# A change to a kernel

A Trainium2 kernel in Tile for eight cores. Each change is traced through the code before it is run; then its result is given, and at the end why.

## The inputs

From the reference program:

~~~python
D_MODEL = 1024
BATCH = 1
SEQ = 256
DEPTH = 2
GRID_W = 64
CTX_LEN = 256
N_HEADS = D_MODEL // 128
HEAD_DIM = 64
V_DIM = 2 * HEAD_DIM
QK_WIDTH = N_HEADS * 2 * HEAD_DIM
V_WIDTH = N_HEADS * V_DIM
F_GROUPS = 4
F_WIDTH = D_MODEL // 2
F_GROUP_DIM = F_WIDTH // F_GROUPS
IN_WIDTH = 2 * QK_WIDTH + V_WIDTH + F_WIDTH
Q_BLOCK = 128
ROPE_THETA = 10000.0
ROPE_AXIS_DIM = HEAD_DIM // 2
ROPE_HALF = ROPE_AXIS_DIM // 2
ATTN_SCALE = HEAD_DIM ** -0.5
N_EXPERTS = 16
N_GROUPS = 4
EXPERTS_PER_GROUP = N_EXPERTS // N_GROUPS
TOP_K = 2
D_EXPERT = D_MODEL // 2
EPS = 1e-6
kernel_name = "hybrid_diffattn_fourier_groupmoe_dit"
_drawn_inputs = setup_float32
def setup_float32(seed: int = 0) -> dict:
    key = jax.random.key(0)
    ks = jax.random.split(key, 24)
    f32 = jnp.float32
    L, D = DEPTH, D_MODEL
    nrm = lambda k, shape, s: jax.random.normal(k, shape, f32) * s
    return {
        "x": nrm(ks[0], (BATCH, SEQ, D), 1.0),
        "c": nrm(ks[1], (BATCH, D), 1.0),
        "ctx": nrm(ks[2], (BATCH, CTX_LEN, D), 1.0),
        "c_ctx": nrm(ks[3], (D,), 1.0),
        "w_ada": nrm(ks[4], (L, D, 6 * D), 0.5 * D ** -0.5),
        "b_ada": nrm(ks[5], (L, 6 * D), 0.02),
        "g_norm1": 1.0 + nrm(ks[6], (L, D), 0.02),
        "w_in": nrm(ks[7], (L, D, IN_WIDTH), D ** -0.5),
        "lam_qk": nrm(ks[8], (L, 4, HEAD_DIM), 0.1),
        "g_subln": 1.0 + nrm(ks[9], (L, V_DIM), 0.02),
        "w_attn_out": nrm(ks[10], (L, V_WIDTH, D), V_WIDTH ** -0.5),
        "w_four_out": nrm(ks[11], (L, F_WIDTH, D), F_WIDTH ** -0.5),
        "w_gate": nrm(ks[12], (L, D, 2 * D), D ** -0.5),
        "b_gate": nrm(ks[13], (L, 2 * D), 0.02),
        "w_out": nrm(ks[14], (L, D, D), D ** -0.5),
        "g_norm2": 1.0 + nrm(ks[15], (L, D), 0.02),
        "w_router": nrm(ks[16], (D, N_EXPERTS), D ** -0.5),
        "b_router": nrm(ks[17], (N_EXPERTS,), 0.01),
        "w_e_gate": nrm(ks[18], (L, N_EXPERTS, D, D_EXPERT), D ** -0.5),
        "w_e_up": nrm(ks[19], (L, N_EXPERTS, D, D_EXPERT), D ** -0.5),
        "w_e_down": nrm(ks[20], (L, N_EXPERTS, D_EXPERT, D), D_EXPERT ** -0.5),
        "g_final": 1.0 + nrm(ks[21], (D,), 0.02),
    }
def setup_float32(seed=0):
    import zlib
    import numpy as np
    out = dict(_drawn_inputs(seed))
    spreads = {}
    factors = {'g_norm1': 4.028, 'lam_qk': 3.019, 'g_subln': 3.098, 'b_gate': 4.179, 'g_final': 2.75}
    for name, (base, spread) in spreads.items():
        noise = np.random.default_rng([zlib.crc32(name.encode()), seed]).standard_normal(out[name].shape)
        drawn = base * np.exp(spread * noise) if base else spread * noise
        out[name] = __import__('jax').numpy.asarray(drawn.astype(out[name].dtype))
    for name, factor in factors.items():
        out[name] = (out[name] * factor).astype(out[name].dtype)
    return out
def setup_inputs():
    return {k: jnp.asarray(v).astype(jnp.bfloat16) for k, v in setup_float32(0).items()}
~~~

## The kernel

This version passes the check below. Parts that the changes do not touch are left out, as marked.

~~~python
import math
import numpy as np
import concourse.bass as bass
import concourse.tile as tile
from concourse import mybir
bf = mybir.dt.bfloat16
f32 = mybir.dt.float32
hp = mybir.dt.float16
ALU = mybir.AluOpType
ACT = mybir.ActivationFunctionType
AX = mybir.AxisListType
G = [list(range(8))]
R8 = ("core_a", "core_b", "hbm")
EPS = 1e-6
CAPS = (128, 96)
def input_shard_spec():
    return {
        "c": (None, R8),
        "x": (None, None, R8),
        "ctx": (None, None, R8),
        "g_norm1": (None, R8),
        "g_norm2": (None, R8),
# ... lines 23 to 33 left out
def host_tables():
# ... lines 35 to 37 left out
    C = np.zeros((128, 256), np.float32)
    S = np.zeros((128, 256), np.float32)
# ... lines 40 to 44 left out
        S[p] = np.sin(ang[:, ax, i]) * (-1.0 if half == 0 else 1.0)
# ... lines 46 to 49 left out
    CF, SF = np.cos(th) / math.sqrt(128), np.sin(th) / math.sqrt(128)
# ... lines 51 to 54 left out
    CL, SL = (np.cos(ph) / 16).astype(np.float32), (-np.sin(ph) / 16).astype(np.float32)
    L = np.stack([CL.reshape(2, 128, 256), SL.reshape(2, 128, 256)], 0).transpose(2, 1, 0, 3)
# ... lines 57 to 68 left out
def kernel(tc, ins, outs):
    nc = tc.nc
    import ml_dtypes
    C, S, perm, dft, L, tri, tie, iot, iotcol = host_tables()
# ... lines 73 to 78 left out
    t_c32 = nc.inline_tensor(np.ascontiguousarray(c32), name="tables32")
    pid = nc.sync.partition_id()
    gpid = nc.gpsimd.partition_id()
    own = bass.ds(pid * 128, 128)
    gown = bass.ds(gpid * 128, 128)
    with (
        tc.tile_pool(name="w", bufs=1) as W,
        tc.tile_pool(name="act", bufs=1) as A,
        tc.tile_pool(name="tmp", bufs=2) as T,
        tc.psum_pool(name="ps", bufs=1) as PS,
    ):
        def mm(shape, dt=f32):
            return PS.tile(shape, dt, name="mm", tag="mm", bufs=6)
        def tp(shape, dt=hp):
            return PS.tile(shape, dt, name="tp", tag="tp", bufs=2)
        def big(shape, nm, dt=hp):
            return A.tile(shape, dt, name=nm, tag="big", bufs=2)
        def t1(shape, nm, dt=hp):
            return T.tile(shape, dt, name=nm, tag="t1", bufs=4)
        def t2(shape, nm, dt=f32):
            return T.tile(shape, dt, name=nm, tag="t2", bufs=3)
        V, SC, GP, PE = nc.vector, nc.scalar, nc.gpsimd, nc.tensor
        cT = A.tile([128, 2], bf, name="cT")
        nc.sync.dma_start(out=cT[:, 0:1], in_=ins["c_ctx"].rearrange("(p o) -> p o", o=1))
        nc.sync.dma_start(out=cT[:, 1:2], in_=ins["c"].rearrange("o p -> p o"))
        xs = A.tile([128, 4, 128], bf, name="xs")
        ident = A.tile([128, 128], bf, name="ident")
        gn1 = A.tile([128, 2], bf, name="gn1")
        nc.scalar.dma_start(out=xs[:, 0:2, :], in_=ins["ctx"][0].rearrange("(t p) d -> p t d", p=128))
        nc.scalar.dma_start(out=xs[:, 2:4, :], in_=ins["x"][0].rearrange("(t p) d -> p t d", p=128))
        wada = [W.tile([128, 6144], bf, name="wada0", tag="wada")]
        nc.sync.dma_start(out=wada[0][:, 0:2048], in_=ins["w_ada"][0, :, 0:2048])
        nc.sync.dma_start(out=ident[:], in_=t_id[:])
        nc.scalar.dma_start(out=gn1[:], in_=ins["g_norm1"].rearrange("l p -> p l"))
        win = [W.tile([128, 8, 512], bf, name="win0", tag="win")]
        wgt = [W.tile([128, 8, 256], bf, name="wgt0", tag="wgt")]
        wao = [W.tile([128, 8, 128], bf, name=f"wao{l}") for l in range(2)]
        w4 = [W.tile([128, 8, 128], bf, name=f"w4{l}") for l in range(2)]
        wo = [W.tile([128, 8, 128], bf, name=f"wo{l}") for l in range(2)]
        weg = [W.tile([128, 2, 8, 512], bf, name=f"weg{l}", tag="weg", bufs=1) for l in range(1)]
        weu = [W.tile([128, 2, 8, 512], bf, name=f"weu{l}", tag="weu", bufs=1) for l in range(1)]
        wed = [W.tile([128, 2, 4, 1024], bf, name=f"wed{l}", tag="wed", bufs=1) for l in range(1)]
        def load_in(l, D, part=("qk", "vf")):
            src = ins["w_in"][l].rearrange("(k p) n -> p k n", p=128)
            if "qk" in part:
                for j in (1, 0):
                    D(win[l][:, :, j * 128:(j + 1) * 128], src[:, :, bass.ds(pid * 128 + j * 1024, 128)])
            if "vf" in part:
                D(win[l][:, :, 384:512], src[:, :, bass.ds((pid // 2) * 128 + 3072, 128)])
                D(win[l][:, :, 256:384], src[:, :, bass.ds(pid * 128 + 2048, 128)])
        def load_gate(l, D):
            src = ins["w_gate"][l].rearrange("(k p) n -> p k n", p=128)
            D(wgt[l][:, :, 0:128], src[:, :, own])
            D(wgt[l][:, :, 128:256], src[:, :, bass.ds(pid * 128 + 1024, 128)])
        def load_rest(l, D):
            D(wao[l][:], ins["w_attn_out"][l].rearrange("(k p) n -> p k n", p=128))
            s4 = ins["w_four_out"][l].rearrange("(k p) n -> p k n", p=64)
            D(w4[l][0:64], s4)
            D(w4[l][64:128], s4)
            D(wo[l][:], ins["w_out"][l].rearrange("(k p) n -> p k n", p=128))
        def load_down(l, D, e, n):
            c = slice(n * 512, (n + 1) * 512)
            D(wed[l][:, e, :, c], ins["w_e_down"][l, e].rearrange("(k p) n -> p k n", p=128)[:, :, c])
        def load_up(l, D, e):
            D(weg[l][:, e], ins["w_e_gate"][l, e].rearrange("(k p) n -> p k n", p=128))
            D(weu[l][:, e], ins["w_e_up"][l, e].rearrange("(k p) n -> p k n", p=128))
        def load_down(l, D, e):
            D(wed[l][:, e], ins["w_e_down"][l, e].rearrange("(k p) n -> p k n", p=128))
        def hold(dma, trig):
            tc.add_manual_dep(dma.ins, trig.ins.name, mybir.DependencyInfo(mybir.DependencyClass.Sync, mybir.DependencyReason.DATA), reason="yields to what comes first")
            return dma
        probes = A.tile([1, 16], hp, name="probes")
        probed = []
        def arrived(ap):
            i = len(probed)
            probed.append(nc.sync.dma_start(out=probes[0:1, i:i + 1], in_=ap))
            trig = probed[-1]
            def load(out, src):
                d = nc.sync.dma_start(out=out, in_=src)
                tc.add_manual_dep(d.ins, trig.ins.name, mybir.DependencyInfo(mybir.DependencyClass.NoSync, mybir.DependencyReason.DATA), reason="queued behind")
            return load
        def behind(op, name):
            tc.add_manual_dep(op.ins, name, mybir.DependencyInfo(mybir.DependencyClass.NoSync, mybir.DependencyReason.DATA), reason="queued behind")
        def held(trig):
            return lambda out, src: hold(nc.sync.dma_start(out=out, in_=src), trig)
        k16 = A.tile([128, 128 + 1024 + 128 + 1152], hp, name="k16")
        k32 = A.tile([128, 512 + 16 + 9], f32, name="k32")
# ... lines 166 to 170 left out
        def weights1b(D):
            wgt.append(W.tile([128, 8, 256], bf, name="wgt1", tag="wgt"))
            load_gate(1, D)
            load_rest(1, D)
            weg.append(W.tile([128, 2, 8, 512], bf, name="weg1", tag="weg", bufs=1))
            weu.append(W.tile([128, 2, 8, 512], bf, name="weu1", tag="weu", bufs=1))
            wed.append(W.tile([128, 2, 4, 1024], bf, name="wed1", tag="wed", bufs=1))
            load_up(1, D, 0)
        def small(name, shape, src, dt=bf):
            t = A.tile(shape, dt, name=name)
            nc.gpsimd.dma_start(out=t[:], in_=src)
            return t
        bgt = A.tile([128, 2, 2], bf, name="bgt")
        bada = A.tile([128, 2, 6], bf, name="bada")
# ... lines 185 to 195 left out
        wrf = A.tile([128, 16], f32, name="wrf")
        brf = A.tile([128, 16], f32, name="brf")
        nlam = A.tile([128, 2], f32, name="nlam")
        gs = A.tile([128, 2], f32, name="gs")
        bgh = A.tile([128, 2, 2], f32, name="bgh")
        g32 = A.tile([128, 1], f32, name="g32")
        def small_math(trig):
# ... lines 203 to 207 left out
            ls = A.tile([128, 4], f32, name="ls")
            V.tensor_reduce(ls[:], lp[:], AX.X, ALU.add)
            SC.activation(ls[:], ls[:], ACT.Exp)
            for l in range(2):
                li = 0.8 - 0.6 * math.exp(-0.3 * l)
                V.tensor_tensor(nlam[:, l:l + 1], ls[:, 2 * l + 1:2 * l + 2], ls[:, 2 * l:2 * l + 1], ALU.subtract)
                V.tensor_scalar(nlam[:, l:l + 1], nlam[:, l:l + 1], li, None, ALU.subtract)
                hold(V.tensor_scalar(gs[:, l:l + 1], gsub[:, l:l + 1], 1.0 - li, None, ALU.mult), trig)
            hold(V.tensor_copy(g32[:], gfin[:]), trig)
            hold(V.tensor_scalar(bgh[:], bgt[:], 0.5, None, ALU.mult), trig)
        onesh = A.tile([128, 128], hp, name="onesh")
        V.memset(onesh[:], 1.0)
        vpid = nc.vector.partition_id()
        onesf = A.tile([128, 1], f32, name="onesf")
        V.memset(onesf[:], 1.0)
        identh = A.tile([128, 128], hp, name="identh")
        V.tensor_copy(identh[:], ident[:])
        mhalf = A.tile([128, 4], f32, name="mhalf")
        V.memset(mhalf[:], -0.5)
        keyTz = A.tile([128, 4, 128], hp, name="keyTz")
        GP.memset(keyTz[:], 0.0)
        shrz = A.tile([128, 8, 128], hp, name="shrz")
        GP.memset(shrz[:], 0.0)
        indz = A.tile([128, 2, 128], hp, name="indz")
        GP.memset(indz[:], 0.0)
        th = T.tile([128, 2], f32, name="th")
        SC.activation(th[:], cT[:], ACT.Tanh, scale=0.5)
        V.tensor_scalar(th[:], th[:], 0.5, 0.5, ALU.mult, ALU.add)
        sT = A.tile([128, 2], bf, name="sT")
        V.tensor_tensor(sT[:], th[:], cT[:], ALU.mult)
        def allgather(out_ap, in_ap, pattern, kind="repeat"):
            with tc.collective(replica_groups=G, shared_outs=[out_ap], sems=1) as cc:
                (recv,) = cc.sems
                inc = cc.remote_dma_broadcast_einops(out_ap, in_ap, remote_sem=recv, **{kind: pattern})
                sent = list(nc.all_instructions())[-1]
                print("LASTINST", sent.name, type(sent), getattr(sent,'engine',None))
                cc.wait_inc(recv, inc, acquire=[out_ap])
            return sent
        def ada_send(l, chunks, tag):
            n = len(chunks)
            psr = mm([128, n * 16])
            for i, j in enumerate(chunks):
                for s in range(8):
                    c0 = i * 16 + s * 2
                    PE.matmul(psr[:, c0:c0 + 2], lhsT=wada[l][:, j * 1024 + s * 128:j * 1024 + (s + 1) * 128], rhs=sT[:], start=True, stop=True)
            snd = A.tile([128, 8, n, 2], f32, name="snd" + tag)
            done = V.tensor_copy(snd[:].rearrange("p s j t -> p j s t"), psr[:].rearrange("p (j s t) -> p j s t", j=n, s=8))
            if tag == "0":
                load_in(0, held(done), ("qk",))
            rcv = A.tile([128, 8, n * 2], f32, name="rcv" + tag)
            allgather(rcv[:], snd[:].rearrange("p s j t -> p s (j t)"), "R p S f -> S p R f", kind="rearrange")
            return l, chunks, tag, rcv
        def ada_recv(l, chunks, tag, rcv, after=None):
            n = len(chunks)
            m = A.tile([128, n, 2], f32, name="mada" + tag)
            red = V.tensor_reduce(m[:].rearrange("p j t -> p (j t)"), rcv[:].rearrange("p r f -> p f r"), AX.X, ALU.add)
            if after is not None:
                hold(red, after)
            V.tensor_tensor(m[:], m[:], bada[:, l, chunks[0]:chunks[0] + n].unsqueeze(2).broadcast_to([128, n, 2]), ALU.add)
            return {j: m[:, i] for i, j in enumerate(chunks)}
        def scale_of(sc, g, nm):
            a = A.tile([128, 2], f32, name=nm)
            V.tensor_scalar(a[:], sc, 1.0, g, ALU.add, ALU.mult)
            return a
        wvu = [A.tile([128, 8, 256], hp, name=f"wvu{l}", tag="wvu", bufs=1) for l in range(1)]
        def fold(l, trig):
            if l:
                wvu.append(A.tile([128, 8, 256], hp, name="wvu1", tag="wvu", bufs=1))
            SC.copy(wvu[l][:, :, 0:128], win[l][:, :, 256:384])
            for k in range(0, 8, 4):
                pt = tp([128, 4, 128], bf)
                for i in range(4):
                    hold(PE.transpose(pt[:, i], win[l][:, k + i, 384:512], ident[:]), trig)
                wt = t1([128, 4, 128], "wt", bf)
                SC.copy(wt[:], pt[:])
                pu = mm([128, 4, 128])
# ... lines 284 to 286 left out
        xT = A.tile([128, 512], f32, name="xT")
        pt = tp([128, 512], bf)
        for t in range(4):
            PE.transpose(pt[:, t * 128:(t + 1) * 128], xs[:, t], ident[:])
        V.tensor_copy(xT[:], pt[:])
        def sumsq(xT_ap, n, dst):
            sq = t2([128, n], "sq")
            SC.activation(sq[:], xT_ap, ACT.Square)
            for t in range(n // 128):
                PE.matmul(dst(t), lhsT=sq[:, t * 128:(t + 1) * 128], rhs=onesf[:], start=True, stop=True)
        def rstd_of(ss, nt, nm):
            rc = A.tile([128, nt], f32, name="rc" + nm)
            V.tensor_scalar(rc[:], ss, 1.0 / 1024, EPS, ALU.mult, ALU.add)
            GP.tensor_tensor(rc[:], rc[:], mhalf[:, 0:nt], ALU.pow)
            return rc
        def rstd(xT_ap, n, nm):
            nt = n // 128
            p1 = mm([128, nt])
            sumsq(xT_ap, n, lambda t: p1[:, t:t + 1])
            s1 = A.tile([128, nt], f32, name="s1" + nm, tag="s1")
            V.tensor_copy(s1[:], p1[:])
            s8 = A.tile([128, 8, nt], f32, name="s8" + nm, tag="s8")
            allgather(s8[:], s1[:], "R p f -> S p R f")
            ss = A.tile([128, nt], f32, name="ss" + nm)
            V.tensor_reduce(ss[:], s8[:].rearrange("p r f -> p f r"), AX.X, ALU.add)
            return rstd_of(ss[:], nt, nm)
        def rows(rc, nt, nm):
            rh = A.tile([128, nt], bf, name="rh" + nm, tag="rh")
            V.tensor_copy(rh[:], rc[:])
            rl = A.tile([128, nt], bf, name="rl" + nm, tag="rl")
            V.tensor_tensor(rl[:], rc[:], rh[:], ALU.subtract)
            rb = mm([128, nt * 128])
            for t in range(nt):
                for part in (rh, rl):
                    PE.matmul(rb[:, t * 128:(t + 1) * 128], lhsT=part[:, t:t + 1].broadcast_to([128, 128]), rhs=ident[:], start=part is rh, stop=part is rl)
            return rb
        def inverse(rc, nt, nm):
            ri = A.tile([128, nt], f32, name="ri" + nm)
            V.reciprocal(ri[:], rc[:])
            return ri
        def spread(rc, nm):
            rb = rows(rc, 4, nm)
            rs_ = A.tile([128, 512], f32, name="rbs" + nm, tag="rbs")
            SC.copy(rs_[:], rb[:])
            return rs_, inverse(rc, 4, nm)
        def norm1_first(a, sh, xr):
            h32 = t2([128, 512], "h32")
            hi = A.tile([128, 512], hp, name="hi0", tag="hhi")
# ... lines 335 to 343 left out
            lo = A.tile([128, 512], hp, name="lo0", tag="hlo")
            V.tensor_tensor(lo[:], h32[:], hi[:], ALU.subtract)
            hia = big([128, 8, 512], "hia")
            allgather(hia[:], hi[:], "R p f -> S p R f")
            loa = big([128, 8, 512], "loa")
            allgather(loa[:], lo[:], "R p f -> S p R f")
            D = arrived((hia[0:1, 0, 0:1]))
            D(k16[:], t_c16[:])
            D(k32[:], t_c32[:])
            D = arrived((loa[0:1, 0, 0:1]))
# ... lines 354 to 359 left out
        def shift_cols(sh, nm):
            sp4 = A.tile([128, 4], hp, name="sp4" + nm)
            V.tensor_copy(sp4[:, 0:2], sh)
            V.tensor_tensor(sp4[:, 2:4], sh, sp4[:, 0:2], ALU.subtract)
            out = A.tile([128, 8, 4], hp, name="shc" + nm)
            allgather(out[:], sp4[:], "R p f -> S p R f")
            return out
        def shift_rows(sh, nm):
            sh16 = A.tile([128, 2], hp, name="sh16" + nm)
            V.tensor_copy(sh16[:], sh)
            pt = tp([2, 128])
            PE.transpose(pt[:], sh16[:], identh[:])
            st = A.tile([2, 128], hp, name="str" + nm)
            V.tensor_copy(st[:], pt[:])
            allgather(shrz[0:2], st[:], "R p f -> S p R f")
        def scaled(xv, a, rbs, streams, nm):
            ua = t2([128, 256 * len(streams)], nm)
            for i, s in enumerate(streams):
                c = slice(i * 256, (i + 1) * 256)
                V.scalar_tensor_tensor(ua[:, c], xv[:, c], a[:, s:s + 1], rbs[:, s * 256:(s + 1) * 256], ALU.mult, ALU.mult)
            return ua
        def norm1_next(a, rbs, rinv):
            ua = scaled(xT[:], a, rbs, [0, 1], "ua")
            hi = A.tile([128, 512], hp, name="hi1", tag="hhi")
            SC.copy(hi[:], ua[:])
            lo = A.tile([128, 512], hp, name="lo1", tag="hlo")
            V.tensor_tensor(lo[:], ua[:], hi[:], ALU.subtract)
            hia = big([128, 8, 512], "hia")
            allgather(hia[:], hi[:], "R p f -> S p R f")
            rc = rstd(xT[:], 512, "n11")
            loa = big([128, 8, 512], "loa")
            allgather(loa[:], lo[:], "R p f -> S p R f")
            weights1b(arrived((loa[0:1, 0, 0:1])))
            return hia, loa, rc
        def layer(l, hT, loT, adas, rbs, rinv, rc1=None, shc=None):
            last = l == 1
            Tn = 256 if last else 512
            lo = 512 - Tn
            streams = [1] if last else [0, 1]
            kp = mm([128, 512])
            for k in range(8):
                PE.matmul(kp[:], lhsT=win[l][:, k, 128:256], rhs=hT[:, k, :], start=k == 0, stop=False)
            qp = mm([128, Tn])
            for k in range(8):
                last_hi = PE.matmul(qp[:], lhsT=win[l][:, k, 0:128], rhs=hT[:, k, lo:512], start=k == 0, stop=False)
            if last:
                rho = A.tile([128, 4], f32, name="rho1")
                V.tensor_tensor(rho[:], rc1[:], rinv[:], ALU.mult)
            fold(l, last_hi)
            vb = A.tile([128, 4, 256], hp, name=f"vb{l}", tag="vb")
            if last:
# ... lines 411 to 414 left out
                ws4 = A.tile([128, 2, 4], f32, name="ws4")
                V.tensor_copy(ws4[:], wsp[:])
                wsh = A.tile([128, 2, 2], f32, name="wsh")
                V.tensor_tensor(wsh[:], ws4[:, :, 0:2], ws4[:, :, 2:4], ALU.add)
                shv = []
                for s in range(2):
# ... lines 421 to 424 left out
                    shv.append(A.tile([128, n], f32, name=f"shv{s}"))
                    SC.copy(shv[s][:], sv[:])
                rb = rows(rho, 4, "rho1")
                rhob = A.tile([128, 512], f32, name="rhob")
                SC.copy(rhob[:], rb[:])
            for t in range(4):
                n = 128 if (last and t < 2) else 256
                vp = mm([128, n])
                for k in range(8):
                    PE.matmul(vp[:], lhsT=hT[:, k, t * 128:(t + 1) * 128], rhs=wvu[l][:, k, 0:n], start=k == 0, stop=k == 7)
                if last:
                    V.scalar_tensor_tensor(vb[:, t, 0:n], vp[:], rho[:, t:t + 1], shv[t // 2][:, 0:n], ALU.mult, ALU.add)
                else:
                    (SC.copy if t % 2 else V.tensor_copy)(vb[:, t, 0:n], vp[:])
            for k in range(8):
                PE.matmul(kp[:], lhsT=win[l][:, k, 128:256], rhs=loT[:, k, :], start=False, stop=k == 7)
            for k in range(8):
                last_lo = PE.matmul(qp[:], lhsT=win[l][:, k, 0:128], rhs=loT[:, k, lo:512], start=False, stop=k == 7)
            if not last:
                small_math(last_lo)
                ada_in = ada_send(0, [2, 3, 4, 5], "0b")
            gt = A.tile([128, 2, Tn], hp, name=f"gt{l}", tag="gt")
            def gates():
                for j in range(2):
                    gp = mm([128, Tn])
                    for k in range(8):
                        PE.matmul(gp[:], lhsT=wgt[l][:, k, j * 128:(j + 1) * 128], rhs=hT[:, k, lo:512], start=k == 0, stop=k == 7)
                    if last:
                        gsp = mm([128, 2])
                        for k in range(8):
                            PE.matmul(gsp[:], lhsT=wgt[l][:, k, j * 128:(j + 1) * 128], rhs=shc[:, k, 1:4:2], start=k == 0, stop=k == 7)
                        gsb = A.tile([128, 2], f32, name=f"gsb{j}")
                        V.tensor_scalar(gsb[:], gsp[:], 0.5, None, ALU.mult)
# ... lines 458 to 462 left out
                    else:
                        SC.activation(gt[:, j], gp[:], ACT.Tanh, bias=bgh[:, l, j:j + 1], scale=0.5)
            if not last:
                gates()
            qk = {}
            for nm, ps_, o in (("k", kp, 0), ("q", qp, lo)):
                hi = A.tile([128, 512], hp, name=nm + "hi", tag=nm + "hi")
                low = A.tile([128, 512], hp, name=nm + "lo", tag=nm + "lo")
                n = 512 - o
                r2 = t1([128, 256], "r2", f32)
                if last:
                    sc_ = wsh[:, 0 if nm == "q" else 1]
                    kr = t2([128, 512], "kr")
# ... lines 476 to 485 left out
                rp = mm([128, 256])
                PE.matmul(rp[:], lhsT=permt, rhs=hi[:, 256:512], start=True, stop=False)
                PE.matmul(rp[:], lhsT=permt, rhs=low[:, 256:512], start=False, stop=True)
                r1 = t1([128, 256], "r1", f32)
                V.tensor_tensor(r1[:], rp[:], rops, ALU.mult)
# ... lines 491 to 495 left out
            oz = A.tile([128, Tn], hp, name=f"oz{l}", tag="oz")
            zp = mm([128, Tn // 2])
            for hf in range(2):
                s = 1 if last else hf
                for i in range(4):
                    tt, cs = i // 2, i % 2
                    c0 = hf * 128 if last else 0
                    w = 128 if last else 256
                    PE.matmul(zp[64 * hf:64 * hf + 64, :], lhsT=vb[:, 2 * s + tt, 128 + 64 * cs:192 + 64 * cs],
                              rhs=seq[:, tt, cs, c0:c0 + w], start=i == 0, stop=i == 3)
            zs = A.tile([128, Tn // 2], hp, name=f"zs{l}", tag="zs")
            SC.copy(zs[:], zp[:])
            za = A.tile([128, 8, Tn // 2], hp, name=f"za{l}", tag="za")
            allgather(za[:], zs[:], "R p f -> S p R f")
            def scores(qt):
                nk = 512 if qt >= 2 else 256
                sm = T.tile([128, 2], f32, name="sm", bufs=4)
                p = T.tile([128, 2, 512], hp, name="p", tag="p", bufs=3)
                for m in range(2):
                    sp = mm([128, nk])
                    mr, qc = slice(64 * m, 64 * m + 64), slice(qt * 128, (qt + 1) * 128)
                    PE.matmul(sp[:], lhsT=qhi[mr, qc], rhs=khi[mr, 0:nk], start=True, stop=False)
                    PE.matmul(sp[:], lhsT=qhi[mr, qc], rhs=klo[mr, 0:nk], start=False, stop=False)
                    PE.matmul(sp[:], lhsT=qlo[mr, qc], rhs=khi[mr, 0:nk], start=False, stop=True)
                    mx = T.tile([128, 1], f32, name="mx", tag=f"mx{m}", bufs=3)
                    V.tensor_reduce(mx[:], sp[:], AX.X, ALU.max)
# ... lines 522 to 524 left out
            def values(qt, nk, sm, p, so, es):
                cf = T.tile([128, 1], f32, name="cf", bufs=3)
# ... lines 527 to 530 left out
                V.scalar_tensor_tensor(es[:, qt % 2:qt % 2 + 1], sm[:, 0:1], EPS, sm[:, 0:1], ALU.mult, ALU.mult)
                pt = tp([128, nk])
                for j in range(nk // 128):
                    PE.transpose(pt[:, j * 128:(j + 1) * 128], a[:, j * 128:(j + 1) * 128], identh[:])
                aT = t1([128, 512], "aT")
                SC.copy(aT[:, 0:nk], pt[:])
# ... lines 537 to 539 left out
                ob = T.tile([128, 128], f32, name="ob")
                SC.activation(ob[:], op[:], ACT.Square, scale=128 ** -0.5, accum_out=so[:, qt % 2:qt % 2 + 1])
                return op
            def normed(so, es, ops):
                first = GP.tensor_tensor(so[:], so[:], es[:], ALU.add)
                GP.tensor_tensor(so[:], so[:], mhalf[:, 0:2], ALU.pow)
                ons = []
                for j, op in enumerate(ops):
                    on = T.tile([128, 128], hp, name="on")
                    V.tensor_scalar(on[:], op[:], so[:, j:j + 1], None, ALU.mult)
                    ons.append(on)
                return first, ons
            def close(qt, on):
                po = tp([128, 128])
                PE.transpose(po[:], on[:], identh[:])
                V.tensor_scalar(oz[:, qt * 128 - lo:(qt + 1) * 128 - lo], po[:], gs[:, l:l + 1], None, ALU.mult)
            nt = Tn // 128
            ns = len(streams)
            mt = A.tile([128, Tn], hp, name=f"mt{l}", tag="mt")
            m2 = t1([128, Tn], "m2")
            oas, mtas = {}, {}
            def send_o(i):
                oas[i] = A.tile([128, 8, 256], hp, name=f"oa{l}{i}", tag="half", bufs=2)
                return allgather(oas[i][:], oz[:, i * 256:(i + 1) * 256], "R p f -> S p R f")
            def four():
                w = Tn // 2
                yf = [mm([128, w]), mm([128, w])]
                for hf in range(2):
                    for r in range(8):
                        PE.matmul(yf[hf][:], lhsT=w4[l][64 * hf:64 * hf + 64, r], rhs=za[64 * hf:64 * hf + 64, r], start=r == 0, stop=r == 7)
                for hf in range(2):
                    c = slice(hf * w, (hf + 1) * w)
                    V.scalar_tensor_tensor(m2[:, c], gt[:, 1, c], 1.0, yf[hf][:], ALU.add, ALU.mult)
            def merge(i):
                c = slice(i * 256, (i + 1) * 256)
                ya = mm([128, 256])
                for r in range(8):
                    PE.matmul(ya[:], lhsT=wao[l][:, r], rhs=oas[i][:, r], start=r == 0, stop=r == 7)
                m1 = t1([128, 256], "m1")
                V.scalar_tensor_tensor(m1[:], gt[:, 0, c], 1.0, ya[:], ALU.add, ALU.mult)
                done = V.tensor_tensor(mt[:, c], m1[:], m2[:, c], ALU.add)
                mtas[i] = A.tile([128, 8, 256], hp, name=f"mta{l}{i}", tag="half", bufs=2)
                allgather(mtas[i][:], mt[:, c], "R p f -> S p R f")
                return done
            qts = list(range(lo // 128, 4))
            n, st, ops, ons = len(qts), {}, {}, {}
            sent = None
            for i in range(n + 3):
                if i < n:
                    st[i] = scores(qts[i])
                j = i - 2
                if 0 <= j < n:
                    if j % 2 == 0:
                        so = T.tile([128, 2], f32, name="so")
                        es = T.tile([128, 2], f32, name="es")
                    ops[j] = values(*st[j], so, es)
                    if j % 2:
                        first, ons[j // 2] = normed(so, es, [ops[j - 1], ops[j]])
                        if sent is not None:
                            behind(first, sent.name)
                j = i - 3
                if 0 <= j < n and j % 2 == 1:
                    close(qts[j - 1], ons[j // 2][0])
                    close(qts[j], ons[j // 2][1])
                    sent = send_o(j // 2)
            if last:
                load_down(l, arrived(oas[0][0:1, 0, 0:1]), 0)
                gates()
            four()
            mdone = merge(0)
            if not last:
                adas[0].update(ada_recv(*ada_in, after=mdone))
            ada = adas[l]
            a2 = scale_of(ada[4], gn2[:, l:l + 1], f"a2{l}")
            ga1 = A.tile([128, 2], f32, name=f"ga1h{l}", tag="ga1h")
            V.tensor_scalar(ga1[:], ada[2], 0.5, None, ALU.mult)
            cap = CAPS[l]
            xv = xT[:, lo:512]
            lgp = [None]
            h2 = A.tile([128, Tn], hp, name=f"h2{l}", tag="hhi")
            h2l = A.tile([128, Tn], hp, name=f"h2l{l}", tag="hlo")
            def finish_up(i):
                s, c = streams[i], slice(i * 256, (i + 1) * 256)
                up = mm([128, 256])
                for r in range(8):
                    PE.matmul(up[:], lhsT=wo[l][:, r], rhs=mtas[i][:, r], start=r == 0, stop=r == 7)
                V.scalar_tensor_tensor(xv[:, c], up[:], ga1[:, s:s + 1], xv[:, c], ALU.mult, ALU.add)
            def finish(i):
                s, c = streams[i], slice(i * 256, (i + 1) * 256)
                if lgp[0] is None:
                    lgp[0] = mm([128, nt, 17])
                sumsq(xv[:, c], 256, lambda t: lgp[0][:, 2 * i + t, 16:17])
                ua = t2([128, 256], "ua2")
                V.scalar_tensor_tensor(ua[:], xv[:, c], a2[:, s:s + 1], rbs[:, s * 256:(s + 1) * 256], ALU.mult, ALU.mult)
                SC.copy(h2[:, c], ua[:])
                V.tensor_tensor(h2l[:, c], ua[:], h2[:, c], ALU.subtract)
                for t in range(2 * i, 2 * i + 2):
                    for part in (h2, h2l):
                        PE.matmul(lgp[0][:, t, 0:16], lhsT=part[:, t * 128:(t + 1) * 128], rhs=wrb[:], start=part is h2, stop=part is h2l)
            finish_up(0)
            if not last:
                merge(1)
                finish(0)
            sw = A.tile([128, ns * 16], f32, name=f"sw{l}")
            shw = mm([128, ns, 16])
            for i, s in enumerate(streams):
                PE.matmul(shw[:, i], lhsT=ada[3][:, s:s + 1].broadcast_to([128, 128]), rhs=wrf[:], start=True, stop=True)
            V.tensor_copy(sw[:], shw[:].rearrange("p s e -> p (s e)"))
            swa = A.tile([128, 8, ns * 16], f32, name=f"swa{l}", tag="swa")
            allgather(swa[:], sw[:], "R p f -> S p R f")
            shift_rows(ada[3], f"h2{l}")
            swr = A.tile([128, ns * 16], f32, name=f"swr{l}")
            if not last:
                finish_up(1)
            finish(ns - 1)
            F = nt * 17
            lgs = A.tile([128, F], f32, name=f"lgs{l}", tag="lgs")
            V.tensor_copy(lgs[:], lgp[0][:].rearrange("p t e -> p (t e)"))
            lga = A.tile([128, 8, F], f32, name=f"lga{l}", tag="lga")
            allgather(lga[:], lgs[:], "R p f -> S p R f")
            ph = tp([128, nt, 128])
            for t in range(nt):
                PE.transpose(ph[:, t], h2[:, t * 128:(t + 1) * 128], identh[:])
            V.tensor_reduce(swr[:], swa[:].rearrange("p r f -> p f r"), AX.X, ALU.add)
            hn = A.tile([128, nt, 128], hp, name=f"hn{l}", tag="hn")
            SC.copy(hn[:], ph[:])
            hna = big([128, 8, nt, 128], "hna")
            allgather(hna[:].rearrange("p r t f -> p r (t f)"), hn[:].rearrange("p t f -> p (t f)"), "R p f -> S p R f")
            D = arrived((hna[0:1, 0, 0, 0:1]))
            load_up(l, D, 1)
            if not last:
                wada.append(W.tile([128, 6144], bf, name="wada1", tag="wada"))
                D(wada[1][:], ins["w_ada"][1])
            load_down(l, D, 1)
            if not last:
                win.append(W.tile([128, 8, 512], bf, name="win1", tag="win"))
                load_in(1, D)
            lgr = A.tile([128, F], f32, name=f"lgr{l}", tag="lgr")
# ... lines 678 to 680 left out
            lg = A.tile([128, nt, 16], f32, name=f"lg{l}", tag="lg")
            V.tensor_tensor(lg[:], lg17[:, :, 0:16], rinv[:, 4 - nt:4].unsqueeze(2).broadcast_to([128, nt, 16]), ALU.mult)
            for t in range(nt):
                V.scalar_tensor_tensor(lg[:, t], lg[:, t], rc2[:, t:t + 1], swr[:, t // 2 * 16:t // 2 * 16 + 16], ALU.mult, ALU.add)
            aff = A.tile([128, nt, 16], f32, name=f"aff{l}", tag="aff")
            SC.activation(aff[:], lg[:], ACT.Tanh, scale=0.5)
            ng = nt * 4
            sel = A.tile([128, ng, 4], f32, name=f"sel{l}", tag="sel")
            V.tensor_tensor(sel[:].rearrange("p (t g) e -> p t (g e)", t=nt), aff[:], brf[:].unsqueeze(1).broadcast_to([128, nt, 16]), ALU.add)
            hi2 = T.tile([128, ng, 2], f32, name="hi2")
            lo2 = T.tile([128, ng, 2], f32, name="lo2")
            V.tensor_tensor(hi2[:], sel[:, :, 0:2], sel[:, :, 2:4], ALU.max)
            V.tensor_tensor(lo2[:], sel[:, :, 0:2], sel[:, :, 2:4], ALU.min)
            sum2 = T.tile([128, ng, 2], f32, name="sum2")
            top2 = T.tile([128, ng, 1], f32, name="top2")
            low2 = T.tile([128, ng, 1], f32, name="low2")
            gsx = T.tile([128, ng, 1], f32, name="gsx")
# ... lines 698 to 704 left out
            gmax = T.tile([128, nt, 1], f32, name="gmax")
            gs4 = gsx[:].rearrange("p (t g) o -> p t (g o)", g=4)
            V.tensor_reduce(gmax[:], gs4, AX.X, ALU.max)
            ing = T.tile([128, ng, 1], f32, name="ing")
            V.tensor_tensor(ing[:].rearrange("p (t g) o -> p t (g o)", g=4), gs4, gmax[:].broadcast_to([128, nt, 4]), ALU.is_equal)
            msk = A.tile([128, ng, 4], f32, name=f"msk{l}", tag="msk")
            V.tensor_tensor(msk[:], sel[:], top2[:].broadcast_to([128, ng, 4]), ALU.is_ge)
            mkh = A.tile([128, nt, 16], hp, name=f"mkh{l}", tag="mkh")
            V.tensor_tensor(mkh[:].rearrange("p t (g e) -> p (t g) e", e=4), msk[:], ing[:].broadcast_to([128, ng, 4]), ALU.mult)
            pos = mm([128, nt, 16])
            for t in range(nt):
                for u in range(t):
                    PE.matmul(pos[:, t], lhsT=onesh[:], rhs=mkh[:, u], start=u == 0, stop=False)
                PE.matmul(pos[:, t], lhsT=trit, rhs=mkh[:, t], start=t == 0, stop=True)
            own2 = bass.ds(vpid * 2, 2)
            kown = A.tile([128, nt, 2], f32, name=f"kown{l}", tag="kown")
            V.scalar_tensor_tensor(kown[:], mkh[:, :, own2], -1024.0, pos[:, :, own2], ALU.mult, ALU.add)
            rho2 = A.tile([128, nt], f32, name=f"rho2{l}")
            GP.tensor_tensor(rho2[:], rc2[:], rinv[:, 4 - nt:4], ALU.mult)
            keyh = A.tile([128, nt, 16], hp, name=f"keyh{l}", tag="keyh")
            gate = A.tile([128, nt, 16], f32, name=f"gate{l}", tag="gate")
            wsum = T.tile([128, nt, 1], f32, name="wsum")
            gownt = A.tile([128, nt, 2], hp, name=f"gown{l}", tag="gown")
            ncol = A.tile([2, 2], f32, name=f"ncol{l}")
            def streams_of_slots(after):
                if last:
                    hold(V.memset(ncol[:], 0.0), after)
                else:
                    pn = mm([128, 16])
                    for t in range(2):
                        PE.matmul(pn[:], lhsT=onesh[:], rhs=mkh[:, t], start=t == 0, stop=t == 1)
                    hold(V.tensor_scalar(ncol[:], pn[0:2, own2], sgn2, None, ALU.mult), after)
            def weights(after):
                hold(V.tensor_scalar(aff[:], aff[:], 0.5, 0.5, ALU.mult, ALU.add), after)
                V.tensor_tensor(gate[:], mkh[:], aff[:], ALU.mult)
                V.tensor_reduce(wsum[:], gate[:], AX.X, ALU.add)
                V.tensor_tensor(wsum[:], wsum[:], rho2[:].unsqueeze(2), ALU.mult)
                V.reciprocal(wsum[:], wsum[:])
                V.tensor_tensor(gownt[:], gate[:, :, own2], wsum[:].broadcast_to([128, nt, 2]), ALU.mult)
            cnt = A.tile([128, 1], f32, name=f"cnt{l}", tag="cnt")
            cnti = A.tile([128, 1], mybir.dt.int32, name=f"cnti{l}", tag="cnti")
            def late(after):
                V.scalar_tensor_tensor(keyh[:], mkh[:], -1024.0, pos[:], ALU.mult, ALU.add)
                pk = tp([16, nt, 128])
                for t in range(nt):
                    hold(PE.transpose(pk[:, t], keyh[:, t], identh[:]), after)
                SC.copy(keyTz[0:16, 0:nt], pk[:])
                pc = mm([128, 16])
                for t in range(nt):
                    PE.matmul(pc[:], lhsT=onesh[:], rhs=mkh[:, t], start=t == 0, stop=t == nt - 1)
                V.tensor_reduce(cnt[:], pc[:], AX.X, ALU.max)
                V.tensor_copy(cnti[:], cnt[:])
            def moe_pass(p):
                S = A.tile([128, nt, 2, cap], hp, name=f"S{l}{p}", tag="vb")
                for t in range(nt):
                    for e in range(2):
                        done = (GP if nt == 4 and t == 3 else V).tensor_scalar(S[:, t, e], iota[:, p * cap:(p + 1) * cap], kown[:, t, e:e + 1], rho2[:, t:t + 1], ALU.is_equal, ALU.mult)
                        if t == 0 and p == 0:
                            first = done
                if p == 0:
                    streams_of_slots(done if last else first)
                for e in range(2):
                    V.tensor_scalar(indz[0:2, e, 0:cap], iota2[:, p * cap:(p + 1) * cap], ncol[:, e:e + 1], None, ALU.is_gt)
                if p == 0:
                    weights(first)
                xg = A.tile([128, 8, 2, cap], hp, name=f"xg{l}{p}", tag="za")
                for k in range(0, 8, 2):
                    pg = mm([128, 2, 2, cap])
                    for i in range(2):
                        for t in range(nt):
                            PE.matmul(pg[:, i], lhsT=hna[:, k + i, t], rhs=S[:, t], start=t == 0, stop=False)
                        gathered = PE.matmul(pg[:, i], lhsT=shrz[:, k + i], rhs=indz[:, :, 0:cap], start=False, stop=True)
                    (SC.copy if k % 4 else V.tensor_copy)(xg[:, k:k + 2], pg[:])
                if p == 0:
                    late(gathered)
                    if not last:
                        nxt.extend(spread(rc2, "B"))
                pgs = mm([cap, 2])
                for e in range(2):
                    for t in range(nt):
                        PE.matmul(pgs[:, e:e + 1], lhsT=S[:, t, e], rhs=gownt[:, t, e:e + 1], start=t == 0, stop=t == nt - 1)
                gsl = A.tile([cap, 2], f32, name=f"gsl{l}{p}", tag="gsl")
                V.tensor_scalar(gsl[:], pgs[:], 0.5, None, ALU.mult)
                SG = A.tile([128, 16, Tn], hp, name=f"SG{l}{p}", tag="SG")
                yrs = {}
                hes = {}
                def expand(e):
                    he = T.tile([128, 4, cap], hp, name="he")
                    g = mm([128, 4, cap])
                    for f in range(4):
                        for k in range(8):
                            PE.matmul(g[:, f], lhsT=weg[l][:, e, k, f * 128:(f + 1) * 128], rhs=xg[:, k, e], start=k == 0, stop=k == 7)
                    u = mm([128, 4, cap])
                    for f in range(4):
                        for k in range(8):
                            PE.matmul(u[:, f], lhsT=weu[l][:, e, k, f * 128:(f + 1) * 128], rhs=xg[:, k, e], start=k == 0, stop=k == 7)
                    tg = t2([128, 4, cap], "tg")
                    SC.activation(tg[:], g[:], ACT.Tanh, scale=0.5)
                    V.scalar_tensor_tensor(tg[:], tg[:], 1.0, g[:], ALU.add, ALU.mult)
                    V.tensor_tensor(he[:], tg[:], u[:], ALU.mult)
                    hes[e] = he
                def contract(e):
                    yn = T.tile([cap, 8, 128], hp, name="yn")
                    for n in range(2):
                        yp = mm([cap, 512])
                        for f in range(4):
                            PE.matmul(yp[:], lhsT=hes[e][:, f], rhs=wed[l][:, e, f, n * 512:(n + 1) * 512], start=f == 0, stop=f == 3)
# ... lines 812 to 816 left out
                    yrs[e] = T.tile([cap, 8, 128], hp, name="yr")
                    allgather(yrs[e][:], yn[:], "R p S f -> S p R f", kind="rearrange")
                def slots(e, rs_):
                    for r in rs_:
                        ee = 2 * r + e
                        bc = mm([128, Tn])
                        PE.matmul(bc[:], lhsT=identh[:, ee:ee + 1].broadcast_to([128, 128]), rhs=keyTz[:, 0:nt].rearrange("p t f -> p (t f)"), start=True, stop=True)
                        if r % 2:
                            bs = t1([128, Tn], "bs")
                            SC.copy(bs[:], bc[:])
                            V.tensor_scalar(SG[:, ee], bs[:], iotc[:, l, p:p + 1], None, ALU.is_equal)
                        else:
                            V.tensor_scalar(SG[:, ee], bc[:], iotc[:, l, p:p + 1], None, ALU.is_equal)
                expand(0)
                slots(0, range(0, 4))
                expand(1)
                if p == 0 and not last:
                    ada_in1 = ada_send(1, [0, 1, 2, 3, 4, 5], "1")
                slots(0, range(4, 8))
                contract(0)
                contract(1)
                slots(1, range(8))
                if p == 0 and not last:
                    adas.append(ada_recv(*ada_in1))
                    nxt.append(shift_cols(adas[1][0], "1"))
                yp = mm([128, Tn])
                for e in range(2):
                    for r in range(8):
                        PE.matmul(yp[:], lhsT=yrs[e][:, r], rhs=SG[0:cap, 2 * r + e], start=e + r == 0, stop=e + r == 8)
                for i, s in enumerate(streams):
                    c = slice(i * 256, (i + 1) * 256)
                    V.scalar_tensor_tensor(xv[:, c], yp[:, c], ada[5][:, s:s + 1], xv[:, c], ALU.mult, ALU.add)
            nxt = []
            moe_pass(0)
            most = nc.values_load(cnti[0:1, 0:1], min_val=0, max_val=Tn)
            with tc.If(most > cap, preferred_fallthrough_block=False):
                for p in range(1, -(-Tn // cap)):
                    moe_pass(p)
            return nxt
        ada0 = ada_recv(*ada_send(0, [0, 1], "0"))
        rc0 = rstd(xT[:], 512, "n10")
        rb0 = rows(rc0, 4, "n10")
        xr0 = t2([128, 512], "xr0")
        V.tensor_tensor(xr0[:], xT[:], rb0[:], ALU.mult)
        a1 = scale_of(ada0[1], gn1[:, 0:1], "a10")
        hia, loa = norm1_first(a1, ada0[0], xr0)
        rbs = A.tile([128, 512], f32, name="rbsA", tag="rbs")
        SC.copy(rbs[:], rb0[:])
        adas = [ada0]
        rbs, rinv, shc = layer(0, hia, loa, adas, rbs, inverse(rc0, 4, "A"))
        a1 = scale_of(adas[1][1], gn1[:, 1:2], "a11")
        hia, loa, rc1 = norm1_next(a1, rbs, rinv)
        layer(1, hia, loa, adas, rbs, rinv, rc1, shc)
        xv = xT[:, 256:512]
        fo = A.tile([128, 256], hp, name="fo")
        V.scalar_tensor_tensor(fo[:], xv, g32[:, 0:1], rbs[:, 256:512], ALU.mult, ALU.mult)
        rcf = rstd(xv, 256, "fin")
        pf = tp([128, 256])
        for t in range(2):
            PE.transpose(pf[:, t * 128:(t + 1) * 128], fo[:, t * 128:(t + 1) * 128], identh[:])
        fn = A.tile([128, 256], hp, name="fn")
        V.tensor_copy(fn[:], pf[:])
        fa = big([128, 8, 2, 128], "fa")
        allgather(fa[:].rearrange("p r t f -> p r (t f)"), fn[:], "R p f -> S p R f")
        rhof = A.tile([128, 2], f32, name="rhof")
        V.tensor_tensor(rhof[:], rcf[:], rinv[:, 2:4], ALU.mult)
        fr = big([128, 2, 8, 128], "fr", bf)
        V.tensor_scalar(fr[:, 0], fa[:, :, 0], rhof[:, 0:1], None, ALU.mult)
        V.tensor_scalar(fr[:, 1], fa[:, :, 1], rhof[:, 1:2], None, ALU.mult)
        for t, eng in enumerate((nc.sync, nc.scalar)):
            eng.dma_start(out=outs[0][0, t * 128:(t + 1) * 128, :], in_=fr[:, t].rearrange("p r f -> p (r f)"))
~~~

## The check

Each version is built for the chip and then run in the instruction-level simulator with its race detector on. The run must end, and the outputs must be finite and agree with the reference within bounds. A version can fail by a data race, a semaphore race, a deadlock, NaN or inf, wrong values, a read of memory that it has not written, or a refusal by the build. The simulator fills memory that was never written with NaN and refuses most reads of bytes that still belong to an earlier tile. Tile gives a tile its slot at its first write; tiles of one tag take their slots in the order in which the code first writes them, while other ready work may be reordered; a deadlock over slots is found when the kernel is built. The race detector takes semaphore waits and drains, with what follows from them, as order. Queue order serves between TensorE's matmuls and transposes, except in the row-tile case below; on another engine it does not order a compute instruction's write after an earlier compute instruction's read, whatever the distance. It also counts as data races, when nothing orders them, two engines on one PSUM bank and 32-partition quadrant, reads included; two matmuls from different row tiles of one tiling mode into one bank and quadrant; and two Pool instructions in which different Q7 cores both read or both write the same 16 partitions, the cores being counted from each operand's start partition. A wait on an engine's compute instruction covers its earlier compute instructions. Most reads of SBUF or PSUM bytes last written under another tensor's name are refused, padding included.

## Change 1, to the kernel above

~~~diff
--- before.py
+++ after.py
@@ -240,7 +240,6 @@
                 (recv,) = cc.sems
                 inc = cc.remote_dma_broadcast_einops(out_ap, in_ap, remote_sem=recv, **{kind: pattern})
                 sent = list(nc.all_instructions())[-1]
-                print("LASTINST", sent.name, type(sent), getattr(sent,'engine',None))
                 cc.wait_inc(recv, inc, acquire=[out_ap])
             return sent
         def ada_send(l, chunks, tag):
@@ -849,10 +848,34 @@
             nxt = []
             moe_pass(0)
             most = nc.values_load(cnti[0:1, 0:1], min_val=0, max_val=Tn)
-            with tc.If(most > cap, preferred_fallthrough_block=False):
+            with tc.If(most > cap, preferred_fallthrough_block=False) as more:
                 for p in range(1, -(-Tn // cap)):
                     moe_pass(p)
+                if last:
+                    final(rbs, rinv)
+            if last:
+                with more.Else():
+                    final(rbs, rinv)
             return nxt
+        def final(rbs, rinv):
+            xv = xT[:, 256:512]
+            fo = A.tile([128, 256], hp, name="fo")
+            V.scalar_tensor_tensor(fo[:], xv, g32[:, 0:1], rbs[:, 256:512], ALU.mult, ALU.mult)
+            rcf = rstd(xv, 256, "fin")
+            pf = tp([128, 256])
+            for t in range(2):
+                PE.transpose(pf[:, t * 128:(t + 1) * 128], fo[:, t * 128:(t + 1) * 128], identh[:])
+            fn = A.tile([128, 256], hp, name="fn")
+            V.tensor_copy(fn[:], pf[:])
+            fa = big([128, 8, 2, 128], "fa")
+            allgather(fa[:].rearrange("p r t f -> p r (t f)"), fn[:], "R p f -> S p R f")
+            rhof = A.tile([128, 2], f32, name="rhof")
+            V.tensor_tensor(rhof[:], rcf[:], rinv[:, 2:4], ALU.mult)
+            fr = W.tile([128, 2, 8, 128], bf, name="fr", tag="wgt")
+            V.tensor_scalar(fr[:, 0], fa[:, :, 0], rhof[:, 0:1], None, ALU.mult)
+            V.tensor_scalar(fr[:, 1], fa[:, :, 1], rhof[:, 1:2], None, ALU.mult)
+            for t, eng in enumerate((nc.sync, nc.scalar)):
+                eng.dma_start(out=outs[0][0, t * 128:(t + 1) * 128, :], in_=fr[:, t].rearrange("p r f -> p (r f)"))
         ada0 = ada_recv(*ada_send(0, [0, 1], "0"))
         rc0 = rstd(xT[:], 512, "n10")
         rb0 = rows(rc0, 4, "n10")
@@ -867,21 +890,3 @@
         a1 = scale_of(adas[1][1], gn1[:, 1:2], "a11")
         hia, loa, rc1 = norm1_next(a1, rbs, rinv)
         layer(1, hia, loa, adas, rbs, rinv, rc1, shc)
-        xv = xT[:, 256:512]
-        fo = A.tile([128, 256], hp, name="fo")
-        V.scalar_tensor_tensor(fo[:], xv, g32[:, 0:1], rbs[:, 256:512], ALU.mult, ALU.mult)
-        rcf = rstd(xv, 256, "fin")
-        pf = tp([128, 256])
-        for t in range(2):
-            PE.transpose(pf[:, t * 128:(t + 1) * 128], fo[:, t * 128:(t + 1) * 128], identh[:])
-        fn = A.tile([128, 256], hp, name="fn")
-        V.tensor_copy(fn[:], pf[:])
-        fa = big([128, 8, 2, 128], "fa")
-        allgather(fa[:].rearrange("p r t f -> p r (t f)"), fn[:], "R p f -> S p R f")
-        rhof = A.tile([128, 2], f32, name="rhof")
-        V.tensor_tensor(rhof[:], rcf[:], rinv[:, 2:4], ALU.mult)
-        fr = big([128, 2, 8, 128], "fr", bf)
-        V.tensor_scalar(fr[:, 0], fa[:, :, 0], rhof[:, 0:1], None, ALU.mult)
-        V.tensor_scalar(fr[:, 1], fa[:, :, 1], rhof[:, 1:2], None, ALU.mult)
-        for t, eng in enumerate((nc.sync, nc.scalar)):
-            eng.dma_start(out=outs[0][0, t * 128:(t + 1) * 128, :], in_=fr[:, t].rearrange("p r f -> p (r f)"))
~~~

### Trace

1. The hunks in order.
 - `allgather`: a `print` goes; `sent` and the collective stay.
 - End of `layer`: the `If` gets a handle `more`. For `last`, `final(rbs, rinv)` is traced inside the `If` after the extra passes, and again inside `more.Else()`.
 - New `final`: the old tail as a function, with one altered line. `fr` moves from `big` (pool A, tag "big", bufs 2) to pool W, tag "wgt", bufs 1.
 - End of kernel: the old tail goes.

2. The `print`. It emits no instruction, and `sent = list(nc.all_instructions())[-1]` is still assigned before `cc.wait_inc`. `behind(first, sent.name)` receives the same instruction. Nothing changes on the chip.

3. Does Python resolve `final` and its arguments? `final` is bound in `kernel` after `def layer` but before `ada0 = ...` and before either call of `layer`. It uses `xT`, `g32`, `rstd`, `tp`, `identh`, `big`, `W` and `outs`. `g32` and `identh` are created above. `rbs` and `rinv` are `layer`'s parameters, and nothing printed rebinds them there. For l=1 they are the values that layer 0 returned through `nxt.extend(spread(rc2, "B"))`, which the old tail also read from the kernel's scope. Names close.

4. Does each path produce the output exactly once? For l=0, `last` is false: no `final`, no Else, and `nxt` is returned as before. For l=1, Tn=256 and cap=96, so `range(1, -(-256 // 96))` is p=1, 2.
 If `most > 96`, passes 1 and 2 add into `xv = xT[:, 256:512]`, then `final` reads `xT[:, 256:512]`.
 Otherwise Else reads xT after pass 0 alone, exactly the state after the old skipped `If`. Both 128-row blocks of `outs[0]` are written in either block. The arithmetic is unchanged.

5. Could cores take different branches and leave a collective without its peers? `most` comes from `cnti`, `cnt` from `V.tensor_reduce(cnt[:], pc[:], AX.X, ALU.max)`, and `pc` from `onesh` times `mkh` over all tokens and all 16 experts. `mkh` is built from `lg`, and the logits come from `allgather(lga[:], lgs[:], ...)`. The reduction's lines are partly left out. The printed ones slice by core only at `own2`, which feeds `kown`, `ncol` and `gownt` and not `cnt`. `onesh` sums over partitions, so every partition holds the same counts and reading `cnti[0:1, 0:1]` suffices. `moe_pass` already holds collectives whose membership depends on this same agreement. All eight cores choose alike.

6. Does Else directly follow its `If`? Between the two `with` statements stands only the Python test `if last:`, which emits nothing. That meets the stated form.

7. Tile `fr` in "wgt". A wgt tile is [128, 8, 256] bf16: 2048 × 2 = 4096 B per partition. `fr` is [128, 2, 8, 128] bf16: 2048 × 2 = 4096 B. The slot does not grow.
 Who holds it? wgt0 is followed by wgt1, first written by `load_gate(1, D)` in `weights1b`. wgt1's last reads are the matmuls of `gates()` in layer 1, both for `gp` and for `gsp`. Those are issued before `four()` and `merge(0)`, hence well before `moe_pass`. No extra pass reads `wgt`. So `fr`'s first write waits for those matmuls, which depend on nothing in `final`. No slot cycle arises.

8. The second `fr`, in Else, wants the slot of the first, in `If`. Its releasers are the two output DMAs of a block that did not run. Could Else wait on increments that never come? The same question covers `fo`, `rcfin`, `s1`, `s8`, `ssfin`, `fn` and `rhof`, each traced twice with one buffer. Tile owns all these semaphores, and its If/Else is a supported construct scheduled as a discrete unit. No line here writes a manual wait between the blocks: `hold`, `behind` and `arrived` are absent from `final` and `rstd`. No printed fact yields a missing increment. Repeated names are already in use too: "hia" is made once in `norm1_first` and once in `norm1_next`.

9. The "big" order: hia, loa, hna, hia, loa, hna, then `fa` in the If and `fa` in Else, with two slots. Layer 1's hia and loa have their last reads in q, k, v and gates, long before. hna1 is read as late as pass 2 in the If. There `fa` follows hna1 and can take the slot that loa or hia freed. The old code needed a second slot for `fr` behind hna1; this code does not. In Else, hna1's readers are those of pass 0, and `fa` has a free slot beside it. Order of first writes equals code order, with no wait on something later.

10. The remote writes into `fa` and `s8`. A fast core may reach Else and broadcast while a slow peer is still ahead of its branch. Would bytes still in use be overwritten, or `recv` counted wrongly? `tc.collective(... shared_outs=[out_ap], sems=1)` announces the destination, and peers wait for its ready signal. The receiver then does `cc.wait_inc(recv, inc, acquire=[out_ap])` before `V.tensor_reduce(ss[:], ...)` or the scaling of `fa`. Every core builds one program, so the slot addresses agree. How the builder places a collective's semaphores around a block boundary is not printed; no fault is shown by the lines.

11. Operands. `fo` is written by VectorE from SBUF inputs that all start at partition 0. `pf` is fp16 PSUM from fp16 `fo` and `identh`, as before. `rstd(xv, 256, "fin")` squares on ScalarE and its matmuls write columns of `p1`, each a single group with `start=True, stop=True`; `V.tensor_copy(s1...)` reads them afterwards.
 `fr[:, 0]` is [128, 8, 128], as is `fa[:, :, 0]`, and `rhof[:, 0:1]` is an fp32 pointer scalar. All of `fr` is written before the two DMAs read its halves. The DMAs come from SP and ACT with no cast, provided the output is bf16 as it was before. The Trainium skill's DMA page ties casts to GpSimd; none is introduced.

12. Are the mm and tp rings safe? In `final`, `p1` is one mm tile, copied out, and `pf` one tp tile, copied to `fn`. Neither waits on a later tile. The extra passes close all their PSUM tiles with the final addition into `xv`. Bank and quadrant overlap between engines is ordered by Tile's dependencies.

13. The output DMAs sit at the end of a conditional block. Their sources are read by nobody afterwards, and the kernel's closing drain covers them. The two versions of the stores to `outs` lie in exclusive blocks.

14. Weighing. No printed line gives a race, a missing write, an illegal operand or a space overrun. The riskiest new access is the peers' write of `fa` within Else, closed by `cc.wait_inc(recv, inc, acquire=[out_ap])` together with the collective's ready signals and the common `most`. What remains is builder behaviour for collectives and reused slots in paired blocks, where a hang or semaphore race would be the likeliest form. The forecast is a pass.

Verdict before the run: it passes the check (chance of passing: 78 in 100).

### Result

The version passed the check.

## Why change 1 passed

A near version deadlocked:

~~~text
concourse.bass_interp.DeadlockException: Deadlock detected!
Tile fr_3938 (needed by I-3939, InstTensorScalarPtr from kernel.py::875) is waiting for a slot of tag 'big' of pool 'act' (bufs=2); all of that tag's slots are held by fa_3931, hna_2891.
If the tiles on a line above must be live at the same time, raise bufs= for their tag or give some of them another tag.
Core 0, ins I-3941, InstDMACopy from kernel.py::878 deadlocked waiting for instruction I-3939, InstTensorScalarPtr from kernel.py::875 to complete in instruction I-3941
[cut]
~~~

From that version to this one:

~~~diff
--- before.py
+++ after.py
@@ -872,5 +872,5 @@
             rhof = A.tile([128, 2], f32, name="rhof")
             V.tensor_tensor(rhof[:], rcf[:], rinv[:, 2:4], ALU.mult)
-            fr = big([128, 2, 8, 128], "fr", bf)
+            fr = W.tile([128, 2, 8, 128], bf, name="fr", tag="wgt")
             V.tensor_scalar(fr[:, 0], fa[:, :, 0], rhof[:, 0:1], None, ALU.mult)
             V.tensor_scalar(fr[:, 1], fa[:, :, 1], rhof[:, 1:2], None, ALU.mult)
~~~

The riskiest place was the slot for `fr`, now first written inside a conditional arm. In the near version `fr = big([128, 2, 8, 128], "fr", bf)` made a third claim on "big" (bufs=2): the message names `fa_3931` and `hna_2891` as holders, with `fr_3938` waiting. `fa` must stay live, because both `tensor_scalar` calls read it to write `fr`. `hna` is first written before the `If`, and the extra `moe_pass(p)` calls inside it still read it. Likely, a tile from outside the conditional that an arm reads is freed only after the whole conditional. `fr` inside an arm then waits on something that cannot come first. The message proves the two holders; neither the release rule nor the arm is printed.

The old tail also used `big` for `fr`, but it stood after the join, where `hna` could be released.

The passing line `W.tile(..., name="fr", tag="wgt")` takes wgt1's slot. Its last readers are the matmuls in `gates()`, traced before `four()` and so before the `If`, and no pass reads `wgt`. Both tiles are 4096 B per partition. `fa` needs only the slot beside `hna`, which hia and loa of layer 1 had left free by then.

Tile found the near deadlock while building, so no program reached a chip.

The trace in hindsight. The forecast was right. Steps 7 and 9 decided it: step 7 showed that wgt1's readers end before the conditional, and step 9 that `fr` no longer asks for "big" behind hna1. Step 9 did not say why that second slot would be missing inside an arm, namely that hna1 stays held there; the near version's message supplies it. Step 8 rested on builder behaviour for paired arms, and step 10 left the collectives' semaphores at block boundaries open. The pass settles both for the build and the simulator only. Step 5 rested partly on left-out reduction lines; the pass supports agreement for this input alone, and the arm not taken in that run was not run.

To carry over. When a kernel's tail moves into the arms of a conditional, check for each new tile that its tag has a slot beside those of the tiles live together with it, counting as held each tile from outside the conditional that an arm still reads, since such a tile may not free its slot inside it.
